# A change to a kernel

A Trainium2 kernel in raw Bass. Each change is traced through the code before it is run; then its result is given, and at the end why.

## The inputs

From the reference program:

~~~python
D_MODEL = 1024
BATCH = 1
SEQ = 512
DEPTH = 1
MEM_LEN = 256
RET_HEADS = 4
RET_HEAD_DIM = 128
RET_WIDTH = RET_HEADS * RET_HEAD_DIM
DIFF_HEADS = 4
DIFF_HALF_DIM = 64
DIFF_V_DIM = 2 * DIFF_HALF_DIM
DIFF_WIDTH = DIFF_HEADS * DIFF_V_DIM
MIX_WIDTH = RET_WIDTH + DIFF_WIDTH
IN_COLS = 4 * RET_WIDTH + 3 * DIFF_WIDTH
MEM_HEADS = 4
MEM_HEAD_DIM = D_MODEL // MEM_HEADS
D_FF = 2816
CHUNK = 128
Q_BLOCK = 128
EPS = 1e-6
NEG_BIG = -1e30
NEG_INF = -1e30
BIG = 1e30
NSA_HEADS = 16
NSA_GROUPS = 4
NSA_HPG = NSA_HEADS // NSA_GROUPS
NSA_DH = 64
NSA_SCALE = NSA_DH ** -0.5
CMP_BLOCK = 32
CMP_STRIDE = 16
CMP_HIDDEN = 128
SEL_BLOCK = 64
SEL_TOPK = 16
N_LOCAL_FORCED = 2
WINDOW = 512
SEL_QBLOCK = 32
WIN_QBLOCK = 128
ML_HEADS = 4
ML_DH = 128
ML_CHUNK = 64
CONV_WIDTH = 4
MEM_DH = 128
MEM_SCALE = MEM_DH ** -0.5
D_FF_2 = -(-8 * D_MODEL // (3 * 256)) * 256
N_BRANCH = 3
NSA_Q = NSA_HEADS * NSA_DH
NSA_KV = NSA_GROUPS * NSA_DH
ML_W = ML_HEADS * ML_DH
def setup_inputs(seed=0):
    out = dict(first_inputs(seed))
    for name, value in second_inputs(seed + 1).items():
        if name != "x":
            out[name + "_2"] = value
    return out
def setup_inputs(seed=0):
    import zlib
    import numpy as np
    out = dict(_drawn_inputs(seed))
    spreads = {}
    factors = {'norm_ffn1': 3.304,
     'ret_norm': 5.545,
     'diff_q_norm': 4.184,
     'diff_k_norm': 4.155,
     'diff_norm': 3.497,
     'norm_mem_q': 8.0,
     'norm_mem_kv': 8.0,
     'mem_q_norm': 8.0,
     'mem_k_norm': 8.0,
     'norm_ffn2': 6.054,
     'cmp_pe_k_2': 64.0,
     'ml_conv_b_2': 28.545,
     'g_mem_2': 5.377,
     'cmp_w1_k_2': 5.018,
     'cmp_w2_k_2': 5.064,
     'cmp_pe_v_2': 8.0,
     'ml_head_g_2': 8.0}
    for name, (base, spread) in spreads.items():
        noise = np.random.default_rng([zlib.crc32(name.encode()), seed]).standard_normal(out[name].shape)
        drawn = base * np.exp(spread * noise) if base else spread * noise
        out[name] = __import__('jax').numpy.asarray(drawn.astype(out[name].dtype))
    for name, factor in factors.items():
        out[name] = (out[name] * factor).astype(out[name].dtype)
    return out
~~~

## The kernel

This version passes the check below. Parts that the changes do not touch are left out, as marked.

~~~python
from contextlib import ExitStack, contextmanager
import numpy as np
import concourse.bass as bass
from concourse import mybir
F32 = mybir.dt.float32
F32R = mybir.dt.float32r
ACT = mybir.ActivationFunctionType
ALU = mybir.AluOpType
AX = mybir.AxisListType
P = 128
D = 1024
T = 512
M = 256
KD = D // P
TT = T // P
MT = M // P
FF = 2816
KF = FF // P
# ... lines 19 to 21 left out
CMP_L, CMP_S, CMP_N = 32, 16, 31
GATE_COLS = 56
GROUPS = 4
# ... lines 25 to 28 left out
EARLY = ((6, (0, 1)), (4, (2, 3)), (1, ()))
# ... lines 30 to 55 left out
LONGER = (KD, 3 * KD)
# ... lines 57 to 70 left out
KV1 = dict(products=16, splits=16, highs=16, pieces=2, free0=2, free1=2, free2=2, free3=2, free4=1, free5=1, free6=1, free7=2, sqs=1, rcp=1, rinv=1,
           turned=1, dve=2)
MEMA = dict(products=16, splits=16, highs=16, free0=4, free1=4, free2=4, free4=4, free5=4, free6=8, free7=4, stats=4,
            spreads=4, sqs=4, rcp=4, rinv=4, normed=4, scores=8, negmax=8, dve=20, probs=8, turned=8, outs=8, hhis=KD,
            hlos=KD, plows=3, xs=8, squares=KD, sums=KD - 1, cleared=1)
# ... lines 76 to 89 stand in the diff
ML_NORM = dict(sqs=4, stats=4, rcp=4, rinv=4, spreads=4, cats=4)
KV2 = dict(products=8, free2=1, free6=1, free4=1, free5=1)
MEM2 = dict(products=4, splits=4, highs=4, free0=2, free1=2, scores=8, free4=4, free5=4, negmax=8, dve=16, probs=8,
# ... lines 93 to 113 left out
    def at(self, name, more=0):
        value = self.base.get(name, 0) + more
        if self.turn is not None and self.events.get(name, 0):
            value = self.turn * self.events[name] + value
        return value
# ... lines 119 to 131 left out
def build(nc, xT, memT, mem2T, par, con, tab, headtab, w8, w7, w4, gatew, cmpw1, cmpw2, outT):
    with ExitStack() as ctx:
        def sb(name, *shape):
            return ctx.enter_context(nc.sbuf_tensor(name, [P, *shape], F32))
        def sbr(name, *shape):
            return ctx.enter_context(nc.sbuf_tensor(name, [P, *shape], F32R))
        def sem(name):
            return ctx.enter_context(nc.semaphore(name))
        bank = [ctx.enter_context(nc.psum_tensor(f"bank{b}", [P, 512], F32)) for b in range(8)]
        x = sb("x", KD, T)
        hhi, hlo = sbr("hhi", KD, T), sbr("hlo", KD, T)
        def twofold(name, *shape):
            with nc.sbuf_tensor(name + "_r", [P, *shape], F32R) as rounded:
                pass
            return sb(name, *shape), rounded
        hid, hid_r = twofold("hid", KF, T)
        with nc.sbuf_tensor("bigr", [P, KD, T], F32R) as bigr:
# ... lines 149 to 155 left out
        consts = sb("consts", K_BASE)
        tables, tables_r = twofold("tables", NTAB)
        gate_w = sb("gate_w", KD, GATE_COLS)
        w2 = sb("w2", P + 64)
# ... lines 160 to 166 stand in the diff
        PT, PT_r = twofold("PT", TT, T)
        sc = sb("sc", 2, T)
        ex = sb("ex", 3, T)
        lanes = sb("lanes", 64)
# ... lines 171 to 176 left out
        big8 = big[:, :].rearrange("p (k t) -> p k t", k=KD)
# ... lines 178 to 183 left out
        sqh = silu[:, 1:3, :]
        PTc = o_sb[:, 1, :]
        exs = [ex[:, 0, :], ex[:, 1, :], ex[:, 2, :], o_sb[:, 0, :]]
        w1k, w1v = w1c[:, 0:CMP_L // 2, :], w1c[:, CMP_L // 2:CMP_L, :]
# ... lines 188 to 194 stand in the diff
        vb_all = hid[:, 16:18, :].rearrange("p a (b c) -> p (a b) c", c=2 * P)
        rows = hid[:, 18:22, :]
        PTr = hid[:, 8:12, :]
# ... lines 198 to 232 left out
        lprod = lanes[:, 18:20]
        maxs = lanes[:, 20:22]
# ... lines 235 to 242 stand in the diff
        gain = sb("gain", KD)
        warm = sb("warm", 16)
        least_square = sb("least_square", HEADS, TT)
        sum_square = sb("sum_square", TT)
# ... lines 247 to 256 left out
        twins = sem("key_twins_copied")
        decays = sem("decay_strip_loaded")
        stored = sem("stored")
        free = [sem(f"bank{b}_free") for b in range(8)]
        products = sem("panel_products")
        stats = sem("sums_over_partitions")
        scores = sem("scores_made")
# ... lines 264 to 276 left out
        xs = sem("x_tiles")
        negmaxs = sem("negated_maxima")
# ... lines 279 to 284 stand in the diff
        cats = sem("head_outputs")
        mems = sem("memory_normed")
        pads = sem("padding_zeroed")
        dves = sem("vector_steps")
# ... lines 289 to 297 left out
        highs = sem("panel_high_parts")
        splits = sem("panels_split")
# ... lines 300 to 312 left out
        def _(sp):
            n = Counts()
            panel = {8: 0, 7: 0, 4: 0}
            source = {8: w8, 7: w7, 4: w4}
            before = RING
            for phase, (turns, events, ktiles) in enumerate(STREAM):
                c = slots_used(len(ktiles))
                per = {k: ktiles.count(k) for k in set(ktiles)}
                first = 0
                if events is KV1:
                    for p in range(16):
# ... lines 324 to 326 left out
                        src = w8[first_k:first_k + 12, :, 2 * (p % 4):2 * (p % 4) + 2, :]
                        for h in range(2):
                            part = src[6 * h + w:6 * h + w + 2].rearrange("b p k c -> p b (k c)")
                            dst = slot[p % RING][:, 4 * h:4 * h + 4, :].rearrange("p (b k) c -> p b (k c)", b=2)
                            sp.dma_start(dst, part).then_inc(loaded[p % RING], 16)
# ... lines 332 to 334 left out
                if events is KV2 or events is MEM2:
                    for p in range(events["products"]):
                        sp.wait_ge(products, n.at("products", p + 1 - RING))
                        if events is MEM2:
                            src, dst = w8[panel[8] + 3 * p], slot[p % RING][:, :, :]
                        elif p < 4:
                            src, dst = w8[panel[8] + 36 + 3 * p + 1], slot[p % RING][:, :, :]
                        else:
                            first_v, q = panel[8] + 36 + 2, p - 4
                            src = w8[first_v:first_v + 10:3, :, 2 * q:2 * q + 2, :].rearrange("h p k c -> p h (k c)")
                            dst = slot[p % RING][:, :, :].rearrange("p (h k) c -> p h (k c)", h=HEADS)
                        sp.dma_start(dst, src).then_inc(loaded[p % RING], 16)
# ... lines 347 to 350 left out
                if events is MEMA:
                    for p in range(16):
                        sp.wait_ge(splits, n.at("splits", p + 1 - RING))
                        src = w8[panel[8] + (6 * (p // 2) + 2 + p % 2 if p < 8 else 16 + p)]
                        sp.dma_start(slot[p % RING][:, :, :], src).then_inc(loaded[p % RING], 16)
# ... lines 356 to 359 left out
                if events is ML:
                    for p in range(16):
                        sp.wait_ge(products, n.at("products", p + 1 - RING))
                        dst = slot[p % RING][:, :, :]
                        if 2 <= p < 6:
                            first_v = panel[8] + 2
                            src = w8[first_v:first_v + 13:4, :, 2 * (p - 2):2 * (p - 2) + 2, :].rearrange("h p k c -> p h (k c)")
                            dst = dst.rearrange("p (h k) c -> p h (k c)", h=HEADS)
                        else:
                            c = p if p < 2 else p - 4
                            src = w8[panel[8] + 4 * (c // 3) + (0, 1, 3)[c % 3]]
                        sp.dma_start(dst, src).then_inc(loaded[p % RING], 16)
# ... lines 372 to 375 left out
                if events is NSA:
                    for p in range(16):
                        sp.wait_ge(products, n.at("products", p + 1 - RING))
                        dst = slot[p % RING][:, :, :]
                        if 3 <= p < 7:
                            first_v = panel[8] + 3
                            src = w8[first_v:first_v + 13:4, :, 2 * (p - 3):2 * (p - 3) + 2, :].rearrange("h p k c -> p h (k c)")
# ... lines 383 to 389 stand in the diff
                    n.past(events)
                    continue
                if events is MIX:
                    at = panel[8]
                    for p in range(36):
                        sp.wait_ge(products, n.at("products", p + 1 - RING))
                        dst, i, d = slot[p % RING][:, :, :], (p - 8) // 5, (p - 8) % 5
                        if p < 8:
                            step = 4 if p < 4 else 3
                            first_v = at + 2 + (0 if p < 4 else 16)
                            src = w8[first_v:first_v + 3 * step + 1:step, :, 2 * (p % 4):2 * (p % 4) + 2, :]
                            src = src.rearrange("h p k c -> p h (k c)")
                            dst = dst.rearrange("p (h k) c -> p h (k c)", h=HEADS)
                        elif p < 28:
                            src = w8[at + (16 + 3 * i + d if d < 2 else 4 * i + (0, 1, 3)[d - 2])]
                        else:
                            src = w8[at + p]
                        sp.dma_start(dst, src).then_inc(loaded[p % RING], 16)
# ... lines 408 to 411 left out
                if phase == 0:
                    for j in range(c):
                        sp.dma_start(slot[j][:, 0:8, :], w8[j]).then_inc(loaded[j], 16)
                    n.past(events)
                    panel[8] += c
                    first = 1
                with n.turns(sp, turns - first, events) as i:
                    for j, k in enumerate(ktiles):
# ... lines 420 to 422 left out
                        src = source[k][bass.ds(at, 1)].rearrange("a p k c -> p (a k) c")
                        sp.dma_start(slot[s][:, 0:k, :], src).then_inc(loaded[s], 16)
# ... lines 425 to 434 left out
        def _(pool):
# ... lines 436 to 440 left out
            def add_square(k, parity, width=T):
                pool.wait_ge(squares, n.at("squares", k + 1))
                pool.wait_ge(sums, n.at("sums", k))
                pool.tensor_tensor(ssum[:, 0:width], ssum[:, 0:width], sq[:, parity, 0:width],
                                   ALU.add).then_inc(sums, 1)
# ... lines 446 to 450 left out
            def split(nth, j, product=None, kt=KD, load=1, halves=False, pieces=1, pair=None):
# ... lines 452 to 456 left out
                if product != "act":
                    pool.tensor_tensor(high, w, nought.unsqueeze(2).to_broadcast([P, KD, P]), ALU.add).then_inc(highs, 1)
                pool.wait_ge(highs, n.at("highs", nth + 1))
                if halves:
                    pool.tensor_tensor(low[:, 0:4, :], w[:, 0:4, :], high[:, 0:4, :].bitcast(F32),
                                       ALU.subtract).then_inc(longer, 1)
                    w, high, low = w[:, 4:kt, :], high[:, 4:kt, :], low[:, 4:kt, :]
                step = kt // pieces
# ... lines 465 to 469 left out
                pool.tensor_tensor(low, w, high.bitcast(F32), ALU.subtract).then_inc(splits, 1)
# ... lines 471 to 596 left out
        def _(pe):
            n = Counts()
            def panel(j, out, moving, stationary_tokens=False, k0=0, ks_=KD, start=True, stop=True, load=1):
# ... lines 600 to 642 left out
            def emptied(b, more=0):
                pe.wait_ge(free[b], n.at(f"free{b}", more))
# ... lines 645 to 683 left out
                    tile_columns(k, events.get("free3", 0))
# ... lines 685 to 1314 left out
            def sparse_panel(c, a, b, ahead={}):
                p, out = c if c < 3 else c + 4, bank[c % 2][:, :]
                high, low = (parts[p % 2][:, part, :, :] for part in range(2))
                if a == 0:
                    pe.wait_ge(splits, n.at("splits", ahead.get("splits", 0) + p + 1))
# ... lines 1320 to 1332 left out
            pe.wait_ge(shifted, 16 * 2 * (GROUPS + 1))
# ... lines 1334 to 1342 left out
            pe.matmul(bank[3][:, 0:GROUPS * CMP_N], w2[:, 0:P], hidk, start=True, stop=True).then_inc(stats, 1)
# ... lines 1344 to 1351 left out
            def next_panel(c, a, b):
                out, (high, low) = bank[c][:, :], (parts[c][:, part, :, :] for part in range(2))
                if a == 0:
                    pe.wait_ge(splits, n.at("splits", NSA["splits"] + c + 1))
# ... lines 1356 to 1362 left out
            def sparse_values(q, a, b):
                high, low = (parts[(3 + q) % 2][:, part, :, :] for part in range(2))
                if a == 0:
                    pe.wait_ge(splits, n.at("splits", 3 + q + 1))
                for m in range(a, b):
# ... lines 1368 to 1374 stand in the diff
                                   start=(q == 0 and m < 16 and m % 4 == 0), stop=(q == 3 and m >= 16 and j == 1))
                if b == 24:
                    mm.then_inc(products, 1)
            def woven(first, count, piece):
                while count:
                    p, a = divmod(first, 24)
                    b = min(24, a + count)
# ... lines 1382 to 1397 stand in the diff
                emptied(2, 1 + 2 * g)
                for t in range(TT):
                    mm = pe.transpose(bank[2][:, t * P:(t + 1) * P], ssum[:, t * P:(t + 1) * P], ident)
                mm.then_inc(cturned, 1)
            def sparse_scores(s):
                g, pair, br, row = s // 16, s // 8 % 2, s // 4 % 2, s % 4
# ... lines 1404 to 1413 stand in the diff
                    emptied((6, 3)[odd], s)
                    for b in range(s % 4 + 1):
                        mm = pe.transpose(bank[(6, 3)[odd]][:, b * P:(b + 1) * P],
                                          exs[(2 * s + odd) % 4][:, b * P:(b + 1) * P], ident)
                    mm.then_inc(turned, 1)
            def sparse_out(c):
                g, pair, br = c // 4, c // 2 % 2, c % 2
                out = bank[(7, 2)[pair]]
                emptied(6, 4 * c + 4)
# ... lines 1423 to 1429 stand in the diff
                for j in range(TT):
                    for odd in range(2):
                        mm = pe.matmul(out[64 * odd:64 * odd + 64, j * P:T],
                                       v_sparse[:, j, g * P + 64 * br:g * P + 64 * br + 64], PTs[odd][:, j, j * P:T],
# ... lines 1434 to 1438 left out
            sparse_panel(2, 12, 24)
            woven(0, 20, sparse_values)
# ... lines 1441 to 1447 stand in the diff
                    if g == GROUPS - 1 and s < STEPS:
                        woven(3 * p + 2 * nth, 2 - nth, next_panel)
                    elif s < 5:
                        woven(values_done, fill[nth], sparse_values)
# ... lines 1452 to 1455 left out
                    if nth == 0:
                        if s >= 6 and s % 4 == 2:
                            sparse_out((s - 6) // 4)
                        if 2 <= s < STEPS + 2:
# ... lines 1460 to 1466 stand in the diff
            pe.wait_ge(acts, n.at("acts"))
            def gated_panel(c, a, b):
                p, out = c if c < 2 else c + 4, bank[c % 2][:, :]
                high, low = (parts[p % 2][:, part, :, :] for part in range(2))
# ... lines 1471 to 1498 left out
            def gated_scores(i, j):
# ... lines 1500 to 1502 left out
                pe.matmul(bank[4 + j % 2][:, 0:T - j * P], ks[:, i % 2, j * P:(j + 1) * P], qs[:, i % 2, j * P:T],
                          start=True, stop=True).then_inc(scores, 1)
# ... lines 1505 to 1527 left out
            for i in range(HEADS):
                o, nq, nk = 3 * i + 2, 3 * i + 3, 3 * i + 4
                last = i == HEADS - 1
# ... lines 1531 to 1665 left out
        def _(act):
# ... lines 1667 to 1702 left out
            def copy(out, source, b, scale=1.0):
                act.activation(out, source, ACT.Copy, scale=scale).then_inc(free[b], 1)
# ... lines 1705 to 1747 left out
            def ffn_up():
# ... lines 1749 to 1757 left out
                for part in EARLY:
                    last = part == EARLY[-1]
# ... lines 1760 to 2024 left out
            def query_tile(h, c):
# ... lines 2026 to 2030 left out
                made = act.activation(sqh[:, c, :], made_in, ACT.Square)
# ... lines 2032 to 2034 left out
            def memory_exponentials(h, pair):
                act.wait_ge(negmaxs, n.at("negmax", 2 * h + pair + 1))
                for s in range(2):
                    a = 2 * pair + s
                    made = act.activation(exm[a][:, 0:M], bank[4 + pair][:, s * M:(s + 1) * M], ACT.Exp,
# ... lines 2040 to 2052 left out
            for h in range(HEADS):
                last = h == HEADS - 1
# ... lines 2055 to 2070 left out
                if last:
                    for p in (10, 11):
                        act.wait_ge(loaded[p % RING], 16 * n.at(f"loads{p % RING}", 1 + p // RING))
                        act.activation(cross_parts[p][:, 0, :, :], slot[p % RING][:, :, :], ACT.Copy).then_inc(highs, 1)
# ... lines 2075 to 2083 left out
            for c in range(2):
                act.wait_ge(outs, n.at("outs", 7 + c))
                act.activation(cross_high[:, 6 + c, :], bank[(7, 2)[c]][:, :], ACT.Copy).then_inc(hhis, 1)
# ... lines 2087 to 2100 left out
            for rows_to in range(2):
                half = slice(64 * rows_to, 64 * rows_to + 64)
                act.dma_start(w1k[half, :, :], cmpw1[0:64, rows_to:CMP_L:2, :]).then_inc(cmp_loaded, 16)
                act.dma_start(w1v[half, :, :], cmpw1[64:P, 1 - rows_to:CMP_L:2, :]).then_inc(cmp_loaded, 16)
# ... lines 2105 to 2109 left out
            for k in range(KD):
                act.wait_ge(h32s, n.at("h32s", k + 1))
                act.activation(hhi[:, k, :], h32[:, k, :], ACT.Copy).then_inc(hhis, 1)
# ... lines 2113 to 2142 left out
            act.wait_ge(free[2], n.at("free2", 1))
            act.activation(lf[:, 3, :, :], ifp[:, :, 4:8], ACT.Abs).then_inc(acts, 1)
            act.wait_ge(acts, 2)
            act.activation(lf[:, 3, :, :], lf[:, 3, :, :], ACT.Exp, scale=-1.0).then_inc(acts, 1)
# ... lines 2147 to 2150 left out
            shifted_copies(GROUPS)
            place_group(2)
            act.wait_ge(free[3], n.at("free3", 2))
# ... lines 2154 to 2159 stand in the diff
            act.wait_ge(acts, n.at("acts", 1))
            act.activation(hidk, bank[3][:, 0:all_n], ACT.Silu, bias=pebias[:, 0:1]).then_inc(free[3], 1)
            act.wait_ge(turned, n.at("turned", 1))
            act.activation(pebias[:, 1:2], bank[6][:, bias_at:bias_at + 1], ACT.Copy).then_inc(acts, 1)
            act.wait_ge(acts, n.at("acts", 2))
            act.wait_ge(dves, n.at("dve", 1))
            for a in range(4):
                mm = act.activation(hidv[:, :, a, 0:CMP_N], bank[6][:, 0:all_n].rearrange("p (g b) -> p g b", g=GROUPS),
# ... lines 2168 to 2190 stand in the diff
                    act.wait_ge(turned, n.at("turned", 2 * s + odd + 1))
                    b = (6, 3)[odd]
                    copy(PTs[odd][:, 0:row + 1, row * P:(row + 1) * P],
                         bank[b][:, 0:(row + 1) * P].rearrange("p (a b) -> p a b", a=row + 1), b)
            def sparse_exponentials(s):
                for odd in range(2):
                    b, k, width = 4 + odd, (2 * s + odd) % 4, (s % 4 + 1) * P
                    act.wait_ge(free[b], n.at(f"free{b}", s + 1))
                    act.activation(exs[k][:, 0:width], scs[k][:, 0:width], ACT.Exp, bias=least[:, k:k + 1], scale=-1.0,
                                   accum_out=esum[:, k:k + 1]).then_inc(exps, 1)
# ... lines 2201 to 2211 stand in the diff
                    act.wait_ge(products, n.at("products", 7))
                    for t, b in enumerate((0, 1, 2, 7)):
                        copy(v_sparse[:, t, :], bank[b][:, :], b)
# ... lines 2215 to 2235 stand in the diff
                act.wait_ge(products, n.at("products", (nth if nth < 2 else nth + 4) + 1))
                if i >= 1:
                    act.wait_ge(dves, n.at("dve", 12 * i - 12 + (8, 12)[c]))
                copy(xp[:, c, 3:T + 3], bank[nth % 2][:, :], nth % 2)
            def conv_silu(i, c):
                act.wait_ge(dves, n.at("dve", 12 * i + (8, 12)[c]))
                at = C_HEAD + C_HEADN * i + 8 + c
                act.activation((qs, ks)[c][:, i % 2, :], o_sb[:, c, :], ACT.Silu, bias=params[:, at:at + 1]).then_inc(convs, 1)
            def gate_exponentials(i):
                for j in range(TT):
                    act.wait_ge(dves, n.at("dve", 12 * i + j + 1))
                    act.activation(gate_decay[:, j, 0:T - j * P], gate_decay[:, j, 0:T - j * P], ACT.Exp,
                                   scale=-1.0).then_inc(exps, 1)
# ... lines 2249 to 2252 left out
            def gated_squares(i):
                act.wait_ge(outs, n.at("outs", i + 1))
                act.activation(var[:, :], bank[7][:, :], ACT.Square)
                act.activation(sum_square[:, :], bank[3][:, 0:TT], ACT.Square, scale=EPS ** 0.5).then_inc(sqs, 1)
# ... lines 2257 to 2276 left out
            for i in range(HEADS):
                last = i == HEADS - 1
# ... lines 2279 to 2303 left out
            def merge_high(q, product, load=1):
# ... lines 2305 to 2307 left out
                act.activation(merge_parts[q][:, 0, 0:kt, :], slot[q][:, 0:kt, :], ACT.Copy).then_inc(highs, 1)
            def branch_high(k):
                act.activation(cat_high[k], hid[:, k, :], ACT.Copy).then_inc(hhis, 1)
            for h in range(HEADS):
                memory_exponentials(h, 0)
                memory_exponentials(h, 1)
                if h == HEADS - 1:
                    act.wait_ge(cats, n.at("cats"))
                    act.wait_ge(free[2], n.at("free2"))
                    act.wait_ge(free[7], n.at("free7"))
                    act.wait_ge(scores, n.at("scores", 2 * HEADS))
# ... lines 2319 to 2380 left out
        def _(dve):
# ... lines 2382 to 2418 left out
            def ffn_up(loads=None):
# ... lines 2420 to 2425 left out
                for turns, early in EARLY:
                    first = loads and not done
# ... lines 2428 to 2447 left out
            def norm_memory(g):
                reciprocal_mean(0, 0, 1.0 / D, EPS, M)
                for k in range(KD):
                    last = scaled(memh[:, k, :], memh[:, k, :], params[:, g + k:g + k + 1], M)
# ... lines 2452 to 2543 left out
            def step(instruction):
                instruction.then_inc(dves, 1)
                done[0] += 1
                return done[0]
# ... lines 2548 to 2680 left out
            def memory_probs(h, pair):
# ... lines 2682 to 2685 left out
                for a in (2 * pair, 2 * pair + 1):
                    made = dve.tensor_scalar(exm[a][:, 0:M], exm[a][:, 0:M], rsm[:, a:a + 1], None, ALU.mult)
                made.then_inc(probs, 1)
            for h in range(HEADS):
# ... lines 2690 to 2697 left out
                for c in range(2):
                    dve.wait_ge(free[c], n.at(f"free{c}", h + 1))
                    q = (qs, ks)[h % 2][:, c, :]
                    made = dve.tensor_tensor(q, q, bank[3][:, :], ALU.mult)
                made.then_inc(normed, 1)
# ... lines 2703 to 2706 left out
            for c in range(2):
                dve.wait_ge(hhis, n.at("hhis", 7 + c))
                b = (7, 2)[c]
                dve.tensor_tensor(cross_low[:, 6 + c, :], bank[b][:, :], cross_high[:, 6 + c, :].bitcast(F32),
                                  ALU.subtract).then_inc(free[b], 1)
            for m in range(KD):
                dve.wait_ge(products, n.at("products", 8 + m + 1))
                dve.tensor_tensor(x[:, m, :], bank[cross_bank[m]][:, :], x[:, m, :], ALU.add).then_inc(xs, 1)
# ... lines 2715 to 2727 left out
            dve.wait_ge(free[3], n.at("free3", 1))
            for k in range(KD + 2):
                if k < KD:
                    scaled(h32[:, k, :], x[:, k, :], gain[:, k:k + 1]).then_inc(h32s, 1)
                if k >= 2:
                    dve.wait_ge(hhis, n.at("hhis", k - 1))
                    dve.tensor_tensor(hlo[:, k - 2, :], h32[:, k - 2, :], hhi[:, k - 2, :].bitcast(F32),
                                      ALU.subtract).then_inc(hlos, 1)
            dve.wait_ge(free[3], n.at("free3", 2))
# ... lines 2737 to 2744 left out
            dve.tensor_tensor(ifp[:, :, :], g4[:, :, 48:56],
                              params[:, C_GATEB:C_GATEB + 8].unsqueeze(1).to_broadcast([P, TT, 8]),
                              ALU.add).then_inc(free[2], 1)
            dve.wait_ge(free[2], n.at("free2", 1))
# ... lines 2749 to 2754 left out
            dve.tensor_tensor(lf[:, 1, :, :], lf[:, 0, :, :], lf[:, 3, :, :], ALU.subtract).then_inc(dves, 1)
            dve.tensor_tensor(lf[:, 2, :, :], lf[:, 3, :, :], lf[:, 0, :, :], ALU.subtract).then_inc(dves, 1)
# ... lines 2757 to 2763 left out
            dve.tensor_tensor(rows[0:4, 2, :], bank[3][0:4, :], rows[0:4, 1, :], ALU.add).then_inc(free[3], 1)
            dve.wait_ge(stats, n.at("stats", 2))
            dve.tensor_copy(acol[:, :, :], bank[3][:, 0:16].rearrange("p (t h) -> p h t", t=TT))
            dve.tensor_copy(least_square[:, :, :], bank[3][:, 16:32].rearrange("p (t h) -> p h t", t=TT)).then_inc(free[3], 1)
            n.past(GATES)
            dve.wait_ge(gates_made, 1)
# ... lines 2770 to 2775 stand in the diff
                rows_a, at = slice(32 * a, 32 * a + 32), a // 2 * P + 64 * (a % 2)
# ... lines 2777 to 2792 stand in the diff
                dve.tensor_tensor(c16, c16, cmx.unsqueeze(2).to_broadcast([P, 16, CMP_N]), ALU.subtract).then_inc(cmps, 1)
            def compressed_back(g):
                mul = tables[:, K_CMUL:K_CMUL + TT * CMP_N].rearrange("p (t n) -> p t n", t=TT)
                e4 = rinv[:, :].rearrange("p (t a n) -> p t a n", t=TT, a=4)[:, :, :, 0:CMP_N]
# ... lines 2797 to 2800 left out
            def compressed_division(g):
# ... lines 2802 to 2808 left out
                dve.tensor_tensor(pc16, e16, csum.unsqueeze(2).to_broadcast([P, 16, CMP_N]), ALU.mult).then_inc(cprobs, 1)
            def sparse_minima(s):
                width = (s % 4 + 1) * P
                for odd in range(2):
                    b, k = 4 + odd, (2 * s + odd) % 4
                    dve.wait_ge(scores, n.at("scores", 2 * s + odd + 1))
                    dve.tensor_tensor_reduce(scs[k][:, 0:width], bank[b][:, 0:width],
                                             tables[:, K_CAUS + T - width:K_CAUS + T], 1.0, 3e38,
                                             ALU.add, ALU.min, least[:, k:k + 1]).then_inc(free[b], 1)
            def sparse_probs(s):
                g, pair, br, row, a = s // 16, s // 8 % 2, s // 4 % 2, s % 4, 2 * s % 4
                dve.wait_ge(exps, n.at("exps", 2 * s + 2))
                made = step(dve.reciprocal(rsm[:, a:a + 2], esum[:, a:a + 2]))
                dve.wait_ge(dves, n.at("dve", made))
                for odd in range(2):
                    e, gate = exs[a + odd][:, 0:(row + 1) * P], 12 * g + 3 * (2 * pair + odd) + 1 + br
# ... lines 2825 to 2846 stand in the diff
            done[0] = 0
            def conv(i, c):
# ... lines 2849 to 2852 left out
                for tap in range(4):
                    at = C_HEAD + C_HEADN * i + 4 * c + tap
                    w = params[:, at:at + 1]
                    if tap == 0:
                        made = step(dve.tensor_scalar(y, xp[:, c, 0:T], w, None, ALU.mult))
                    else:
                        dve.wait_ge(dves, n.at("dve", made))
                        made = step(dve.scalar_tensor_tensor(y, xp[:, c, tap:tap + T], w, y, ALU.mult, ALU.add))
# ... lines 2861 to 2868 left out
            def gated_probs(i, j):
                b, w = 4 + j % 2, T - j * P
                dve.wait_ge(exps, n.at("exps", 4 * i + j + 1))
                dve.wait_ge(scores, n.at("scores", 4 * i + j + 1))
# ... lines 2873 to 2897 left out
            for i in range(HEADS):
                last = i == HEADS - 1
# ... lines 2900 to 2923 left out
            for k in range(16):
                dve.wait_ge(hhis, n.at("hhis", k + 1))
                dve.tensor_tensor(cat_low[k], hid[:, k, :], cat_high[k].bitcast(F32), ALU.subtract).then_inc(hlos, 1)
# ... lines 2927 to 2994 left out
def kernel(**inputs):
# ... lines 2996 to 3006 left out
    w8, w7, w4 = [], [], []
# ... lines 3008 to 3033 left out
    w8.extend(_panels(_np, win, [two(kv(0, g), kv(1, g)) for g in range(GROUPS)]))
# ... lines 3035 to 3090 left out
~~~

## The check

Each version is built for the chip and then run in the instruction-level simulator with its race detector on. The run must end, and the outputs must be finite and agree with the reference within bounds. A version can fail by a data race, a semaphore race, a deadlock, NaN or inf, wrong values, a read of memory that it has not written, or a refusal by the build. The simulator fills memory that was never written with NaN and refuses most reads of bytes that still belong to an earlier tile. The race detector takes semaphore waits and drains, with what follows from them, as order. Queue order serves between TensorE's matmuls and transposes, except in the row-tile case below; on another engine it does not order a compute instruction's write after an earlier compute instruction's read, whatever the distance. It also counts as data races, when nothing orders them, two engines on one PSUM bank and 32-partition quadrant, reads included; two matmuls from different row tiles of one tiling mode into one bank and quadrant; and two Pool instructions in which different Q7 cores both read or both write the same 16 partitions, the cores being counted from each operand's start partition. A wait on an engine's compute instruction covers its earlier compute instructions. Most reads of SBUF or PSUM bytes last written under another tensor's name are refused, padding included.

## Change 1, to the kernel above

~~~diff
--- before.py
+++ after.py
@@ -76,14 +76,24 @@
 CMP = dict(products=4, splits=4, highs=4, free0=2, free1=2, dve=1, acts=2, stats=2, free3=2, turned=2, free6=2)
 STEPS = 16 * GROUPS
 QUARTERS = STEPS // 4
-NSA = dict(products=16, splits=16, highs=16, free0=7, free1=7, free2=9, free3=STEPS, free4=STEPS,
+NSA = dict(products=16, splits=16, highs=16, free0=8, free1=10, free2=9, qkhighs=3 * GROUPS, free3=STEPS, free4=STEPS,
            free5=STEPS, free6=STEPS, free7=1 + 2 * GROUPS, twins=GROUPS, cscores=GROUPS, cmps=GROUPS, cexps=GROUPS,
            cprobs=GROUPS, cturned=GROUPS, scores=2 * STEPS, exps=2 * STEPS, probs=2 * STEPS, turned=2 * STEPS, outs=8,
-           dve=5 * GROUPS + STEPS)
-FILL = [(6, 0)] + [(3, 2 + (p < 2)) for p in range(12)] + [(4, 0)]
-V_FILL = [(8, 8)] * 4 + [(12, 0), (0, 0)] + [(5, 4)] * 8
+           dve=7 * GROUPS + STEPS)
+FILL = [(6, 0)] + [(3, 3)] * 6 + [(3, 2)] * 6
+V_FILL = [(8, 8)] * 4 + [(12, 0), (0, 0)] + [(6, 5)] * 6 + [(6, 0)]
+FREED = (0, 0, 1, 3, 3, 4, 4, 6, 5, 7, 7, 8)
+CBANK, CFREED = (1, 1, 0, 1), (1, 5, 6, 9)
 def earlier(c):
-    return c // 2 if c < 3 else (c + 1) // 2 + (c + 1) % 2
+    return FREED[c]
+def woven_records(s):
+    g, p = s // 16, s % 16
+    return V_FILL[p] if g == 0 and p < len(V_FILL) else FILL[p] if 0 < g < GROUPS - 1 and p < len(FILL) else (0, 0)
+def panels_finished(s):
+    made = 3 * 24 + sum(sum(woven_records(a)) for a in range(5, s))
+    return range(made // 24, (made + sum(woven_records(s))) // 24) if s >= 5 else range(0)
+def key_or_pair(c):
+    return (0, 1, None)[c] if c < 3 else (None, 0, 1)[c % 3]
 GATES = dict(outs=1, free7=1, gates=1, acts=5, free2=1, dve=4, stats=2, free3=2, turned=1, free6=1)
 ML = dict(products=16, splits=16, highs=16, free0=6, free1=6, free4=9, free5=9, free6=1, free7=5, mspreads=4,
           dve=48, exps=16, convs=8, scores=16, outs=4)
@@ -160,7 +170,7 @@
         ssum = sb("ssum", T)
         var, var_r = twofold("var", T)
         rinv = sb("rinv", T)
-        silu = sb("silu", 3, T)
+        silu, silu_r = twofold("silu", 3, T)
         qs, qs_r = twofold("qs", 2, T)
         ks, ks_r = twofold("ks", 2, T)
         vs, vs_r = twofold("vs", T)
@@ -188,7 +198,8 @@
         keys2, values2 = (hid[:, a:a + GROUPS + 1, :].rearrange("p g (r a) -> p g r a", r=CMP_S) for a in (0, 8))
         PTs = (PT, hid[:, 8:12, :])
         scs = (sc[:, 0, :], sc[:, 1, :], hid[:, 12, :], hid[:, 13, :])
-        kc_all = hid[:, 15, 0:GROUPS * 64].rearrange("p (g a b) -> p g a b", g=GROUPS, a=2)[:, :, :, 0:CMP_N]
+        kc_both = hid_r[:, 15, 0:GROUPS * 64].rearrange("p (g a) -> p g a", g=GROUPS)
+        kc_parts = kc_both.rearrange("p g (a b) -> p g a b", a=2)[:, :, :, 0:CMP_N]
         hidk = hid[:, 13, 0:GROUPS * CMP_N]
         hidv = hid[:, 14, :].rearrange("p (g a b) -> p g a b", g=GROUPS, a=4)
         gate_rows = hid[0:GATE_COLS, 17, :]
@@ -235,8 +246,9 @@
         nought = lanes[:, 53:54]
         least = lanes[:, 56:60]
         cmx, csum = lanes[:, 24:40], hp[:, 0:16]
-        q_of = (qs, big8[:, 4:6, :], qs, big8[:, 4:6, :])
-        k_of = (ks, big8[:, 6:8, :], ks, big8[:, 6:8, :])
+        q_heads = ((qs_r[:, 0, :], qs_r[:, 1, :], vs_r[:, :], hid_r[:, 6, :]),
+                   (silu_r[:, 2, :], hid_r[:, 14, :], hid_r[:, 21, :], hid_r[:, 7, :]))
+        k_parts = ((ks_r, silu_r[:, 0:2, :]), (bigr[:, 4:6, :], bigr[:, 6:8, :]))
         v_sparse = big8[:, 0:TT, :]
         c16, e16, pc16 = (t[:, :].rearrange("p (a n) -> p a n", n=32)[:, :, 0:CMP_N] for t in (var, rinv, ssum))
         gsum, gsq = vs, silu[:, 0:2, :]
@@ -279,6 +291,8 @@
         probs = sem("probabilities")
         cmps = sem("shifted_compressed_scores")
         cscores = sem("compressed_scores")
+        qkhighs = sem("query_or_key_high_parts")
+        kc_highs = sem("compressed_key_high_parts")
         cexps = sem("compressed_exponentials")
         cprobs = sem("compressed_probabilities")
         cturned = sem("compressed_turned")
@@ -383,7 +397,7 @@
                             dst = dst.rearrange("p (h k) c -> p h (k c)", h=GROUPS)
                         else:
                             c = p if p < 3 else p - 4
-                            src = w8[panel[8] + 4 * (c // 3) + c % 3]
+                            src = w8[panel[8] + 4 * (c // 3) + (c if c < 3 else (c - 1) % 3)]
                         sp.dma_start(dst, src).then_inc(loaded[p % RING], 16)
                     panel[8] += 16
                     before = RING
@@ -1368,7 +1382,7 @@
                     t, j = (m // 4, m // 2 % 2) if m < 16 else ((m - 16) // 2, m % 2)
                     at = (0, 1, 2, 7)[t]
                     if q == 0 and m < 16 and m % 4 == 0:
-                        emptied(at, (2, 1, 0, 1)[t])
+                        emptied(at, (2, 2, 0, 1)[t])
                     out = bank[at][:, :].rearrange("p (h c) -> p h c", h=GROUPS)
                     mm = pe.matmul(out, (hhi if m < 16 else hlo)[:, 2 * q + j, t * P:(t + 1) * P],
                                    (low if m < 16 and m % 2 else high)[:, j::2, :],
@@ -1382,16 +1396,17 @@
                     piece(p, a, b)
                     first, count = first + b - a, count - (b - a)
             def compressed_scores(g):
-                for odd in range(2):
-                    emptied((3 * g + odd) % 2, earlier(3 * g + odd) + 1)
+                for c in (3 * g, 3 * g + 1) if g == 0 else (3 * g + 1, 3 * g + 2):
+                    emptied(c % 2, earlier(c) + 1)
+                emptied(CBANK[g], CFREED[g])
                 emptied(7, 1 + 2 * g if g else 0)
                 if g == 0:
                     emptied(3)
                 for t in range(TT):
-                    for pair in range(2):
-                        at = (2 * t + pair) * 64
-                        out = bank[7][:, at:at + 64].rearrange("p (a b) -> p a b", a=2)[:, :, 0:CMP_N]
-                        mm = pe.matmul(out, q_of[g][:, pair, t * P:(t + 1) * P], kc_all[:, g, :, :], start=True, stop=True)
+                    for a in range(4):
+                        at = (t % 2 * 4 + a) * 64
+                        mm = pe.matmul(bank[7 if t < 2 else CBANK[g]][:, at:at + 64], q_heads[g % 2][a][:, t * P:(t + 1) * P],
+                                       kc_both[:, g, :], start=True, stop=True)
                 mm.then_inc(cscores, 1)
             def turn_compressed(g):
                 pe.wait_ge(cprobs, n.at("cprobs", g + 1))
@@ -1404,10 +1419,12 @@
                 if s % 16 == 0:
                     pe.wait_ge(twins, 32 * n.at("twins", g + 1))
                 for odd in range(2):
-                    half = slice(64 * odd, 64 * odd + 64)
                     emptied(4 + odd, s)
-                    pe.matmul(bank[4 + odd][:, 0:(row + 1) * P], q_of[g][half, pair, row * P:(row + 1) * P],
-                              k_of[g][half, br, 0:(row + 1) * P], start=True, stop=True).then_inc(scores, 1)
+                    for part in range(2):
+                        mm = pe.matmul(bank[4 + odd][:, 0:(row + 1) * P],
+                                       q_heads[g % 2][2 * pair + odd][:, row * P:(row + 1) * P],
+                                       k_parts[g % 2][br][:, part, 0:(row + 1) * P], start=(part == 0), stop=(part == 1))
+                    mm.then_inc(scores, 1)
             def turn_sparse(s):
                 pe.wait_ge(probs, n.at("probs", 2 * s + 2))
                 for odd in range(2):
@@ -1423,7 +1440,7 @@
                 emptied(3, 4 * c + 4)
                 if br == 0:
                     for b in range(2):
-                        emptied(b, (3, 2)[b])
+                        emptied(b, 3)
                     emptied(2, 2 + 2 * g)
                     emptied(7, 2 + 2 * g)
                     pe.matmul(out[:, :], vb_all[:, g, pair * P:(pair + 1) * P], PTc, start=True, stop=True)
@@ -1441,7 +1458,7 @@
             panels_done, values_done = 3 * 24, 20
             for s in range(STEPS + 3):
                 g, p = s // 16, s % 16
-                fill = V_FILL[p] if g == 0 and p < len(V_FILL) else FILL[p] if 0 < g < GROUPS - 1 and p < len(FILL) else (0, 0)
+                fill = woven_records(s)
                 if s < STEPS:
                     sparse_scores(s)
                 for nth in range(2):
@@ -1460,7 +1477,7 @@
                             turn_sparse(s - 2)
                 if p == (4 if g else 5) and s < STEPS:
                     turn_compressed(g)
-                if p == 12 and g < GROUPS - 1:
+                if p == 13 and g < GROUPS - 1:
                     compressed_scores(g + 1)
             n.past(NSA)
             pe.wait_ge(dves, n.at("dve"))
@@ -2154,6 +2171,17 @@
             act.activation(least_square[:, :, :], least_square[:, :, :], ACT.Exp, scale=-2.0).then_inc(acts, 1)
             n.past(GATES)
             place_group(3)
+            def query_or_key(c, ahead=0):
+                g, p, pair, b = c // 3, c if c < 3 else c + 4, key_or_pair(c), c % 2
+                act.wait_ge(products, n.at("products", ahead + p + 1))
+                for odd in range(2):
+                    half = slice(64 * odd, 64 * odd + 64)
+                    if pair is None:
+                        mm = act.activation(k_parts[g % 2][odd][half, 0, :], bank[b][half, :], ACT.Copy, scale=-1.0)
+                    else:
+                        mm = act.activation(q_heads[g % 2][2 * pair + odd][half, :], bank[b][half, :], ACT.Copy, scale=64 ** -0.5)
+                mm.then_inc(qkhighs, 1)
+            query_or_key(0, CMP["products"])
             all_n, bias_at = GROUPS * CMP_N, GROUPS * CMP_N
             act.wait_ge(stats, n.at("stats", 1))
             act.activation(pebias[:, 0:1], bank[3][:, bias_at:bias_at + 1], ACT.Copy).then_inc(acts, 1)
@@ -2168,23 +2196,14 @@
                                     ACT.Silu, bias=pebias[:, 1:2])
             mm.then_inc(free[6], 1)
             act.wait_ge(stats, n.at("stats", 2))
-            for odd in range(2):
-                half = slice(64 * odd, 64 * odd + 64)
-                placed = act.activation(kc_all[half, :, odd, :], bank[3][half, 0:all_n].rearrange("p (g b) -> p g b", g=GROUPS), ACT.Copy)
-            placed.then_inc(free[3], 1)
+            act.activation(kc_parts[:, :, 0, :], bank[3][:, 0:all_n].rearrange("p (g b) -> p g b", g=GROUPS),
+                           ACT.Copy).then_inc(kc_highs, 1)
             n.past(CMP)
-            def query_or_key(c):
-                g, p = c // 3, c if c < 3 else c + 4
-                act.wait_ge(products, n.at("products", p + 1))
-                if c % 3 < 2:
-                    copy(q_of[g][:, c % 3, :], bank[c % 2][:, :], c % 2, 64 ** -0.5)
-                    return
-                k, b = k_of[g], c % 2
-                act.activation(k[0:64, 0, :], bank[b][0:64, :], ACT.Copy, scale=-1.0)
-                copy(k[64:P, 1, :], bank[b][64:P, :], b, -1.0)
+            def key_twins(c):
+                b, (first, second) = c % 2, k_parts[c // 3 % 2]
                 act.wait_ge(free[b], n.at(f"free{b}", earlier(c) + 1))
-                act.dma_start(k[64:P, 0, :], k[0:64, 0, :]).then_inc(twins, 16)
-                act.dma_start(k[0:64, 1, :], k[64:P, 1, :]).then_inc(twins, 16)
+                act.dma_start(first[64:P, :, :].bitcast(F32), first[0:64, :, :].bitcast(F32)).then_inc(twins, 16)
+                act.dma_start(second[0:64, :, :].bitcast(F32), second[64:P, :, :].bitcast(F32)).then_inc(twins, 16)
             def place_sparse(s):
                 row = s % 4
                 for odd in range(2):
@@ -2201,11 +2220,10 @@
             def compressed_exponentials(g):
                 act.wait_ge(cmps, n.at("cmps", g + 1))
                 act.activation(e16, c16, ACT.Exp).then_inc(cexps, 1)
-            query_or_key(0)
             query_or_key(1)
             compressed_exponentials(0)
             query_or_key(2)
-            panels_made = 3 * 24
+            key_twins(2)
             for s in range(STEPS + 3):
                 g, p = s // 16, s % 16
                 if s == 5:
@@ -2215,21 +2233,21 @@
                 if p == (5 if g else 6) and s < STEPS:
                     act.wait_ge(cturned, n.at("cturned", g + 1))
                     copy(PTc, bank[2][:, :], 2)
+                for c in panels_finished(s - 2):
+                    if key_or_pair(c) is None:
+                        key_twins(c)
                 if 2 <= s < STEPS + 2:
                     place_sparse(s - 2)
                 if s < STEPS:
                     sparse_exponentials(s)
-                if p == 15 and g < GROUPS - 1:
-                    compressed_exponentials(g + 1)
+                if p == 0 and 0 < g < GROUPS:
+                    compressed_exponentials(g)
                 if s >= 10 and s % 8 == 3 or s == STEPS + 2:
                     c = (s - 8) // 8
                     act.wait_ge(outs, n.at("outs", c + 1))
                     copy(hid[:, c, :], bank[(7, 2)[c % 2]][:, :], (7, 2)[c % 2])
-                fill = V_FILL[p] if g == 0 and p < len(V_FILL) else FILL[p] if 0 < g < GROUPS - 1 and p < len(FILL) else (0, 0)
-                if s >= 5:
-                    for c in range(panels_made // 24, (panels_made + sum(fill)) // 24):
-                        query_or_key(c)
-                    panels_made += sum(fill)
+                for c in panels_finished(s):
+                    query_or_key(c)
             n.past(NSA)
             def conv_input(i, c):
                 nth = 3 * i + c
@@ -2770,6 +2788,19 @@
             dve.memset(vb_all, 0.0)
             dve.memset(hid[:, 15, 0:GROUPS * 64], 0.0)
             dve.memset(hidv, 0.0).then_inc(dves, 1)
+            def query_low(c):
+                g, pair, b = c // 3, key_or_pair(c), c % 2
+                dve.wait_ge(qkhighs, n.at("qkhighs", c + 1))
+                for odd in range(2):
+                    half, other = slice(64 * odd, 64 * odd + 64), slice(64 * (1 - odd), 64 * (1 - odd) + 64)
+                    if pair is None:
+                        high, low, scale = k_parts[g % 2][odd][half, 0, :], k_parts[g % 2][odd][half, 1, :], -1.0
+                    else:
+                        head, scale = q_heads[g % 2][2 * pair + odd], 64 ** -0.5
+                        high, low = head[half, :], head[other, :]
+                    last = dve.scalar_tensor_tensor(low, bank[b][half, :], scale, high.bitcast(F32), ALU.mult, ALU.subtract)
+                last.then_inc(free[b], 1)
+            query_low(0)
             dve.wait_ge(dves, n.at("dve", 1))
             dve.wait_ge(turned, n.at("turned", 2))
             for a in range(4):
@@ -2777,16 +2808,26 @@
                 last = dve.tensor_copy(vb_all[rows_a, :, at:at + 64],
                                        bank[6][rows_a, 0:GROUPS * 64].rearrange("p (g b) -> p g b", g=GROUPS))
             last.then_inc(free[6], 1)
+            dve.wait_ge(kc_highs, 1)
+            dve.tensor_tensor(kc_parts[:, :, 1, :], bank[3][:, 0:GROUPS * CMP_N].rearrange("p (g b) -> p g b", g=GROUPS),
+                              kc_parts[:, :, 0, :].bitcast(F32), ALU.subtract).then_inc(free[3], 1)
             n.past(CMP)
             done[0] = 0
             def compressed_front(g):
                 c4 = var[:, :].rearrange("p (t a n) -> p t a n", t=TT, a=4)
                 add = tables[:, K_CADD:K_CADD + TT * CMP_N].rearrange("p (t n) -> p t n", t=TT)
                 dve.wait_ge(cscores, n.at("cscores", g + 1))
-                dve.tensor_tensor(c4[:, :, :, 0:CMP_N],
-                                  bank[7][:, :].rearrange("p (t a n) -> p t a n", t=TT, a=4)[:, :, :, 0:CMP_N],
-                                  add.unsqueeze(2).to_broadcast([P, TT, 4, CMP_N]), ALU.add).then_inc(free[7], 1)
+                halves = [(b, c4[:, t:t + 2, :, 0:CMP_N], add[:, t:t + 2, :],
+                           bank[b][:, :].rearrange("p (t a w n) -> p t a w n", t=2, a=4, w=2)[:, :, :, :, 0:CMP_N])
+                          for t, b in ((0, 7), (2, CBANK[g]))]
+                for b, c, mask, s_parts in halves:
+                    s = step(dve.tensor_tensor(c, s_parts[:, :, :, 0, :], mask.unsqueeze(2).to_broadcast([P, 2, 4, CMP_N]),
+                                               ALU.add))
+                dve.wait_ge(dves, n.at("dve", s))
+                for b, c, mask, s_parts in halves:
+                    dve.tensor_tensor(c, s_parts[:, :, :, 1, :], c, ALU.add).then_inc(free[b], 1)
                 dve.wait_ge(free[7], n.at("free7", 2 * g + 2 if g else 1))
+                dve.wait_ge(free[CBANK[g]], n.at(f"free{CBANK[g]}", CFREED[g] + 1))
             def compressed_maxima():
                 s = step(dve.tensor_reduce(cmx, c16, AX.X, ALU.max))
                 dve.wait_ge(dves, n.at("dve", s))
@@ -2825,22 +2866,26 @@
                     dve.tensor_scalar(e, e, rsm[:, a + odd:a + odd + 1], gates[:, row, gate:gate + 1], ALU.mult,
                                       ALU.mult).then_inc(probs, 1)
             dve.wait_ge(zeros_set, 1)
+            query_low(1)
             compressed_front(0)
             compressed_maxima()
+            query_low(2)
             compressed_back(0)
             compressed_division(0)
             for s in range(STEPS + 1):
                 if s < STEPS:
                     sparse_minima(s)
+                for c in panels_finished(s - 1):
+                    query_low(c)
                 if s >= 1:
                     sparse_probs(s - 1)
-                if s < STEPS - 16 and s % 16 == 13:
+                if s < STEPS - 16 and s % 16 == 14:
                     compressed_front(s // 16 + 1)
-                if s < STEPS - 16 and s % 16 == 14:
+                if s < STEPS - 16 and s % 16 == 15:
                     compressed_maxima()
-                if 16 <= s < STEPS and s % 16 == 0:
+                if 16 <= s < STEPS and s % 16 == 1:
                     compressed_back(s // 16)
-                if 16 <= s < STEPS and s % 16 == 1:
+                if 16 <= s < STEPS and s % 16 == 2:
                     compressed_division(s // 16)
             assert done[0] == NSA["dve"], done
             n.past(NSA)
~~~

### Trace

1. Hunks in order.
- Constants: NSA free0 7→8, free1 7→10, qkhighs 12, dve 7·4+64; new FILL, V_FILL, FREED, CBANK, CFREED; helpers `panels_finished`, `key_or_pair`.
- `silu` gains the F32R alias `silu_r`.
- `kc_both`/`kc_parts` on `hid_r[:, 15, 0:256]`.
- `q_heads`, `k_parts` replace `q_of`, `k_of`: qs_r, vs_r, hid_r 6/7/14/21, silu_r, ks_r, bigr 4:8.
- Semaphores qkhighs, kc_highs.
- SP: panel order becomes key, q0, q1 for c≥3.
- PE: `emptied(at, (2,2,0,1))`; compressed_scores into bank 7 and CBANK[g], K=128; sparse_scores in two parts; sparse_out waits free0/free1 ≥3; compressed_scores(g+1) at p==13.
- ACT: `query_or_key` writes high halves; kc high; `key_twins`; compressed_exponentials at p==0.
- DVE: `query_low`; kc low; compressed_front in two adds; schedule one step later.

2. Panel timing. V_FILL[5..12] sums to 0+66+6=72, so made runs 72→144: panels 3, 4, 5 finish at s=8, 10, 12. FILL sums to 6+36+30=72. Group 1: 150 at s=16, 168 at s=19 (c6), 186 at s=22, then +5: 196 at s=24 (c7), 216 at s=28 (c8). Group 2: c9 at 35, c10 at 40, c11 at 44. Values: 20+64+12=96=4·24. All twelve panels are made.

3. Counts. free0 in NSA: c0 (base), c2, the value copy, c4, c6, c8, front(2), c10 give 8 if the base counts c0 outside. `query_low(0)` stands before `n.past(CMP)` on DVE, so its increment falls inside the CMP stretch. CMP keeps free0=2 for four panels, two per bank, so c0's increment is the first of NSA's tally: c0=1, c2=2, values=3, c4=4, c6=5, c8=6, front(2)=7, c10=8. This matches free0=8, FREED (c2 1, c4 3, c6 4, c8 5, c10 7) and CFREED[2]=6.
free1: c1=1, front(0)=2, values=3, c3=4, c5=5, front(1)=6, c7=7, c9=8, c11=9, front(3)=10. This matches FREED (3,4,6,7,8), CFREED (1,5,9) and the total 10. dve: front 2 extra steps per group, 5+2=7.

4. `query_or_key(0, CMP["products"])` waits products base+4+1, the first NSA panel. It now precedes ACT's `stats` 1 wait. The PE position of panel 0 against the stats matmuls is in omitted lines. The printed PE order alone shows no cycle.

5. Operand legality: `query_low` for a pair.
`dve.scalar_tensor_tensor(low, bank[b][half], scale, high...)` has one PSUM input, one SBUF input on `half`, and output on `other` (start 64 or 0, 64 partitions). There is only one SBUF tensor input, so the start-partition rule NCC_IBIR297 of the Trainium skill's "VectorE: DVE Perf Modes" is not touched. The output quadrant may differ from the input's. `c4` adds take one PSUM input each, with patterns of partition plus three dims.

6. Who writes the F32R names before the first PE read?
q heads: ACT writes `half`, DVE writes `other`, all 128 partitions, under the _r name. compressed_scores(g) waits for free of both query panels: g=0 free0≥1, free1≥1; g=1 c4 free0≥4, c5 free1≥5. Covered.
k_parts: ACT part 0 and DVE part 1 on `half`; the twin DMA fills the other half under the same tensor through a bitcast, after free[b] ≥ earlier+1. PE waits `twins` 32·(g+1). Covered.
`kc_both = hid_r[:, 15, ...]` is read as `kc_both[:, g, :]`, all 64 columns. The writers under hid_r are `kc_parts[:, :, 0, :]` (ACT) and `kc_parts[:, :, 1, :]` (DVE), each `0:CMP_N` = 31 of 32 columns. Columns 31 and 63 of each group are not written by them. The last writer there is `dve.memset(hid[:, 15, 0:GROUPS * 64], 0.0)`, unchanged, under the name `hid`. `twofold` makes "hid_r" a separate tensor over the same bytes. The old matmul read `kc_all` with `0:CMP_N` under `hid` and never met this.

7. Following step 6. compressed_scores(0), t=0, a=0: the moving operand is hid_r[:,15,0:64]. Column 31 was last written as `hid` by the memset. The check refuses most reads of bytes last written under another tensor's name, padding included. No printed line writes those columns as hid_r after the memset. Even an earlier FFN write under hid_r would be overwritten by the memset. This read fails on every schedule.

8. Anything earlier? ACT's kc high write to hid_r row 15 against the DVE memset: ACT waits `dves` ≥ base+1 before hidv, and that increment is on the last memset, which covers the earlier ones. Ordered. Bank 3: ACT reads, then DVE reads after `kc_highs` ≥1, so they never overlap; free3 stays at 2. PE's `emptied(3)` at g=0 covers both kc writes. `query_low(0)` reads bank 0 after qkhighs ≥ n.at("qkhighs",1)=1, and qkhighs is incremented on the second ACT copy.
ACT's writes of qs_r in `query_or_key(0)` follow the products wait. Other earlier users of qs than the printed DVE scaling `dve.tensor_tensor(q, q, bank[3][:, :], ALU.mult)` lie in omitted lines. `query_or_key(1)` writes vs_r and hid_r row 6; the order against earlier users of those buffers is in omitted lines too.

9. Later places. q_heads[1] uses hid_r 14 (hidv) and silu_r 2, first written at s=10, long after CMP. Group 2's key c6 overwrites ks_r and silu_r 0:2 at s=19, after its products wait. PE issued that panel after group 0's scores, which ended at s=15, and matmuls complete in order per the Trainium skill's "TensorE: Matmul & The Clock Gate". q_heads[0] is rewritten at s=24 and s=28, likewise ordered. hid rows 6 and 7 receive outputs c=6 (s=59) and c=7 (s=66). Row 6 is group 0/2's head and is free by then. Row 7 is group 3's head 3, and out 7 follows the last scores. compressed_scores(1) at s=13 writes bank 1 after free1≥5; c7 waits for 6. The `twins` waits are for full multiples of 32, with group g+1's twins issued after group g's scores began.

10. Weighing. The semaphore tallies agree with the constants, and no printed access is unordered before the first compressed score. The certain fault is the matmul reading columns 31 and 63 of hid_r row 15, last written as `hid` by the memset. It is met in compressed_scores(0) on every schedule. A build refusal over the F32R operands or a race in omitted lines remains possible but is not shown. The forecast is a refused read of another tensor's bytes.

Verdict before the run: it reads memory that it has not written, or goes out of bounds (chance of passing: 10 in 100).

### Result

The version read memory that it had not written, or went out of bounds.

~~~text
RuntimeError: Attempt to read data for sbuf tensor hid_r (id: 9) accessed memory that's potentially conflicting with
  - hid (line 145, 
~~~

## Trying a fix

Steps 6 and 7 found this: the message's `hid_r` is the read of `kc_both`, and its `hid` (line 145) is likely the zeroing memset; the message is cut there. A repair must zero the padding under `hid_r`, which also leaves the 64-column operand whole.

~~~diff
--- before.py
+++ after.py
@@ -2787,5 +2787,5 @@
             dve.wait_ge(gates_made, 1)
             dve.memset(vb_all, 0.0)
-            dve.memset(hid[:, 15, 0:GROUPS * 64], 0.0)
+            dve.tensor_scalar(hid_r[:, 15, 0:GROUPS * 64], x[:, 0, 0:GROUPS * 64], 0.0, None, ALU.mult)
             dve.memset(hidv, 0.0).then_inc(dves, 1)
             def query_low(c):
~~~

The zeros now land under `hid_r`, so columns 31 and 63 of each group carry the name that the matmul reads. `x` is finite and this engine read it shortly before. The increment on the `hidv` memset still covers the write, and no count moves. The risks are a race in left-out lines over the reused query buffers, a refused operand, or a miscounted wait that the first fault hid. Chance of passing: 66 in 100.

The patched version passed the check.

The run confirms that the naming of the zeroed padding was the whole refusal; the patched version was not run on a chip. The patch quiets the check: the same bytes still get zeros, some perhaps `-0.0`, and no wait or count moves. It gives up a source-free memset for a read of `x`, so the zeros now rest on `x` being finite, which no printed line proves. The try said that a repair must zero the padding under `hid_r`. That may be too strict: a matmul that reads only the written columns, `kc_parts[:, g, :, :]`, and writes only the matching columns of the bank, as the old one did in plain F32 with `kc_all`, would not read the padding, and `compressed_front` reads no other columns. That repair was not run.

## Why change 1 failed

The deciding rule comes from the check: most reads of bytes last written under another tensor's name are refused, padding included, and this matmul's read is one of them. In the kernel before the change, `kc_all` was a view of `hid` cut to `0:CMP_N`, so the names agreed and the padding was not read. By the code only the checker objects: the padding holds ordered zeros in the failing version too, and `compressed_front` reads only `0:CMP_N` of each half. A chip run: not run.

The trace in hindsight. Steps 6 and 7 decided it, and both hold. Steps 4 and 8 rested on left-out lines, as did c0's place in the tally of step 3. The patched version passed, which settles in the simulator the doubts about a cycle, a race there and a build refusal of the F32R operands.

To carry over. When a change moves a read to an alias over the same bytes, or widens it to include padding, list every column read and check that its last writer, memsets included, used that alias's name.
